# A change to a kernel

A Trainium2 kernel in Tile. Each change is traced through the code before it is run; then its result is given, and at the end why.

## The inputs

From the reference program:

~~~python
D_MODEL = 1024
BATCH = 1
SEQ = 1024
DEPTH = 1
CHUNK = 64
Q_BLOCK = 128
HEAD_DIM = 64
MIX_WIDTH = D_MODEL
A_WIDTH = MIX_WIDTH // 2
B_WIDTH = MIX_WIDTH - A_WIDTH
A_HEADS = A_WIDTH // HEAD_DIM
B_HEADS = B_WIDTH // HEAD_DIM
KV_LATENT = 128
IDX_HEADS = 4
IDX_DIM = 32
TOPK_MAX = 256
NUM_BUCKETS = 32
MAX_DISTANCE = 128
ROPE_BASE = 10000.0
RMS_EPS = 1e-6
GN_EPS = 1e-5
FFN_HIDDEN = ((-(-(8 * D_MODEL) // 3) + 255) // 256) * 256
IN_SIZES = [A_WIDTH, KV_LATENT, IDX_HEADS * IDX_DIM, IDX_DIM, IDX_HEADS,
            B_WIDTH, B_WIDTH, B_WIDTH, B_WIDTH]
IN_WIDTH = sum(IN_SIZES)
IN_OFFSETS = [int(o) for o in np.cumsum(IN_SIZES)[:-1]]
kernel_name = "hybrid_dsa_retention_chunk_causal"
_drawn_inputs = setup_inputs
def setup_inputs(seed: int = 0) -> dict:
    key = jax.random.key(seed)
    ks = jax.random.split(key, 20)
    f32 = jnp.float32
    def nrm(k, shape, fan_in):
        return jax.random.normal(k, shape, f32) * fan_in ** -0.5
    def gain(k, shape):
        return 1.0 + 0.02 * jax.random.normal(k, shape, f32)
    return {
        "x": jax.random.normal(ks[0], (BATCH, SEQ, D_MODEL), f32),
        "norm1_w": gain(ks[1], (DEPTH, D_MODEL)),
        "w_in": nrm(ks[2], (DEPTH, D_MODEL, IN_WIDTH), D_MODEL),
        "q_norm_w": gain(ks[3], (DEPTH, HEAD_DIM)),
        "k_norm_w": gain(ks[4], (DEPTH, HEAD_DIM)),
        "kv_norm_w": gain(ks[5], (DEPTH, KV_LATENT)),
        "w_uk": nrm(ks[6], (DEPTH, KV_LATENT, HEAD_DIM), KV_LATENT),
        "w_uv": nrm(ks[7], (DEPTH, KV_LATENT, HEAD_DIM), KV_LATENT),
        "rel_bias": 0.1 * jax.random.normal(ks[8], (NUM_BUCKETS, A_HEADS), f32),
        "ret_gn_w": gain(ks[9], (DEPTH, B_WIDTH)),
        "ret_gn_b": 0.02 * jax.random.normal(ks[10], (DEPTH, B_WIDTH), f32),
        "w_out": nrm(ks[11], (DEPTH, MIX_WIDTH, D_MODEL), MIX_WIDTH),
        "norm2_w": gain(ks[12], (DEPTH, D_MODEL)),
        "w_gate": nrm(ks[13], (DEPTH, D_MODEL, FFN_HIDDEN), D_MODEL),
        "w_up": nrm(ks[14], (DEPTH, D_MODEL, FFN_HIDDEN), D_MODEL),
        "w_down": nrm(ks[15], (DEPTH, FFN_HIDDEN, D_MODEL), FFN_HIDDEN),
    }
def setup_inputs(seed=0):
    import zlib
    import numpy as np
    out = dict(_drawn_inputs(seed))
    spreads = {}
    factors = {'q_norm_w': 8.0,
     'k_norm_w': 8.0,
     'kv_norm_w': 8.0,
     'rel_bias': 8.0,
     'ret_gn_w': 31.586,
     'ret_gn_b': 29.857,
     'norm2_w': 13.065}
    for name, (base, spread) in spreads.items():
        noise = np.random.default_rng([zlib.crc32(name.encode()), seed]).standard_normal(out[name].shape)
        drawn = base * np.exp(spread * noise) if base else spread * noise
        out[name] = __import__('jax').numpy.asarray(drawn.astype(out[name].dtype))
    for name, factor in factors.items():
        out[name] = (out[name] * factor).astype(out[name].dtype)
    return out
~~~

## The kernel

This version passes the check below. Parts that the changes do not touch are left out, as marked.

~~~python
import numpy as np
import concourse.bass as bass
import concourse.tile as tile
from concourse import mybir
F32 = mybir.dt.float32
F32R = mybir.dt.float32r
BF16 = mybir.dt.bfloat16
U32 = mybir.dt.uint32
AF = mybir.ActivationFunctionType
OP = mybir.AluOpType
AX = mybir.AxisListType
PSUM = bass.MemoryType.PSUM
S, D = 1024, 1024
NB = 8
KT = 8
H = 8
DH = 64
TOPK = 256
FFN = 2816
NH = FFN // 128
RMS_EPS = 1e-6
GN_EPS = 1e-5
C_Q, C_C, C_QB, C_KB, C_VB, C_GB = 0, 512, 804, 1316, 1828, 2340
NEG = -1.0e30
BIG = 3.0e38
SUB = 2
# ... lines 27 to 46 left out
    bits = np.tile((np.uint32(1) << np.arange(32, dtype=np.uint32))[None, :], (128, 1))
    eye = np.eye(128, dtype=f)
# ... lines 49 to 65 left out
def extent(v):
    lo = v.offset % v.ap[0][0] if v.ap[0][0] else 0
# ... lines 68 to 81 left out
class Thread:
    def __init__(self, limit, lanes, gate):
        self.limit, self.lanes, self.gate, self.queue, self.active = limit, lanes, gate, [], []
    def fill(self):
        while self.queue and len(self.active) < self.lanes:
            self.active.append(self.queue.pop(0))
        return self.active
class Layer:
    def __init__(self, tc, a, out, stack):
        self.tc, self.nc, self.a, self.out = tc, Engines(self, tc.nc), a, out
        self.clock = {"tensor": 0.0}
        self.busy = {"vector": [], "scalar": [], "gpsimd": []}
        self.issued_at, self.at, self.floor, self.issued = 0.0, 0.0, 0.0, 0
        self.written, self.touched, self.rings = {}, {}, {}
        self.x = a["x"][0]
        self.w_in, self.w_out = a["w_in"][0], a["w_out"][0]
# ... lines 98 to 103 stand in the diff
        ring.append(t[:].tensor.name)
        if len(ring) > bufs:
            self.written[ring[-1]] = [(0, 1 << 30, self.touched.get(ring[-1 - bufs], 0.0), "")]
        return t
    def pd(self, n=512):
        return self.new(self.ps, [128, 512], F32, "d", self.nd)[:, :n]
    def pt(self, n=512):
# ... lines 111 to 122 stand in the diff
        return self.new(self.per, [128, n], dt, tag, bufs)
    def first_loads(self):
        nc, a = self.nc, self.a
        self.half = self.sb([128, 16], tag="half")
        nc.vector.memset(self.half, -0.5)
        nc.scalar.activation(self.small(2, "ss2")[:, 0:1], self.half[:, 0:1], AF.Square)
        self.x_load(0, (nc.sync, nc.sync))
        self.n1 = self.sb([128, KT], tag="n1")
        nc.sync.dma_start(self.n1, a["n1"])
        warm = self.junk()
        nc.vector.memset(warm, 0.0)
        p = self.pd()
        for _ in range(WARM):
            nc.tensor.matmul(p, warm[:, :128], warm[:, :512], start=True, stop=True)
        self.x_load(1, (nc.scalar, nc.scalar))
# ... lines 138 to 147 left out
        self.eye = self.sb([128, 128], tag="eye")
# ... lines 149 to 163 left out
    def constants2(self):
        nc, a = self.nc, self.a
        self.cos = self.st([128, NB, 32], tag="cos")
        self.sin = self.st([128, NB, 32], tag="sin")
        nc.scalar.dma_start(self.cos, a["cos"])
        nc.scalar.dma_start(self.sin, a["sin"])
        self.causal = self.st([128, 128], tag="causal")
        nc.scalar.dma_start(self.causal, a["causal"])
        self.gnw = self.st([128, 512], tag="gnw")
        self.gnb = self.st([128, 512], tag="gnb")
        nc.scalar.dma_start(self.gnw, a["ret_gn_w"].to_broadcast([128, 512]))
        nc.scalar.dma_start(self.gnb, a["ret_gn_b"].to_broadcast([128, 512]))
# ... lines 176 to 190 stand in the diff
            nc.vector.tensor_tensor(bias[:, h:h + 4], bias[:, h:h + 4], far[:, h:h + 4, None].to_broadcast([128, 4, 256]),
                                    op=OP.subtract)
            if h == 4:
                nc.vector.memset(bias[0:64, :, 192:256], NEG)
                self.bias = bias
            yield
    def rsqrt(self, out, ssum, eps, more=None):
        nc = self.nc
        w = ssum.shape[1]
        t = self.small(16, "rq")[:, :w]
        if more is None:
            nc.vector.tensor_scalar(t, ssum, eps, None, op0=OP.add)
        else:
            nc.vector.tensor_scalar(t, ssum, more, eps, op0=OP.add, op1=OP.add)
        nc.gpsimd.tensor_tensor(out, t, self.half[:, :w], op=OP.pow)
    def wpair(self):
        return (self.sb([128, 2336], F32R, tag="whi", bufs=2), self.sb([128, 2336], F32R, tag="wlo", bufs=2))
    def chunk(self, parts, n):
        step = 4 if n <= 256 else 2
# ... lines 210 to 214 left out
    def pieces(self, loads, step, n, rows):
        nc = self.nc
        first, self.warm = not self.warm, True
        hi, lo = self.wpair()
        hi = hi[:, :rows * n].rearrange("p (k n) -> p k n", n=n)
        lo = lo[:, :rows * n].rearrange("p (k n) -> p k n", n=n)
        def fill():
            late = None
            for i, parts in enumerate(loads):
                if late:
# ... lines 225 to 231 stand in the diff
                    o += w
                ks = slice(i * step, i * step + step)
                sub = step // SUB if step % SUB == 0 else step
                for k0 in range(0, step, sub):
                    ks = slice(i * step + k0, i * step + k0 + sub)
                    if late:
                        late()
                    if first and i == 0:
                        nc.vector.tensor_copy(hi[:, ks, :], raw[:, k0:k0 + sub, :])
                    else:
                        nc.scalar.activation(hi[:, ks, :], raw[:, k0:k0 + sub, :], AF.Copy)
                    late = lambda ks=ks, raw=raw, k0=k0: nc.vector.tensor_tensor(
                        lo[:, ks, :], raw[:, k0:k0 + sub, :], hi[:, ks, :].bitcast(F32), op=OP.subtract)
# ... lines 245 to 250 stand in the diff
        hi = self.Thi[:, ks, slot, :]
        self.nc.scalar.activation(hi, v, AF.Copy)
        self.nc.vector.tensor_tensor(self.Tlo[:, ks, slot, :], v, hi.bitcast(F32), op=OP.subtract)
    def transpose_in(self, src, slot, g, scale=None):
        nc = self.nc
        p = self.pt()
# ... lines 257 to 262 left out
    def scale_in(self, p, slot, g, scale):
        nc = self.nc
        for k in range(4):
            kk = 4 * g + k
            nc.scalar.activation(self.Thi[:, kk, slot, :], p[:, k * 128:k * 128 + 128], AF.Identity,
                                 scale=scale[:, kk:kk + 1])
        for k in range(4):
            kk = 4 * g + k
            nc.vector.scalar_tensor_tensor(self.Tlo[:, kk, slot, :], p[:, k * 128:k * 128 + 128],
# ... lines 272 to 278 stand in the diff
            self.at = self.clock["tensor"] + 4.0
            self.go("root", self.x_weigh(b))
    def x_weigh(self, b):
        for g in range(2):
            x = self.xr[b][g].rearrange("p (k n) -> p k n", n=128)
            self.nc.vector.tensor_tensor(x, x, self.n1[:, 4 * g:4 * g + 4, None].to_broadcast([128, 4, 128]), op=OP.mult)
# ... lines 285 to 287 left out
    def x_block(self, b):
        nc = self.nc
        self.until(lambda: b < 4 or b in self.weighed, "root")
        for g in range(2):
            if b < 4:
                self.scale_in(self.xr[b][g], b, g, self.n1)
            else:
                self.split_in(self.xr[b][g], b % 4, g)
        if 4 <= b < NB - 2:
            self.x_load(b + 2, (nc.scalar, nc.scalar))
    def x_stats(self, b):
        nc = self.nc
        x = [self.ma[2 * (b % 2) + s] for s in range(2)]
        for s in range(2):
            nc.sync.dma_start(x[s], self.x[b * 128:(b + 1) * 128, 512 * s:512 * s + 512])
        yield
        ss = self.small(2, "ss2")
        for s in range(2):
            nc.scalar.activation(self.waste(512), x[s], AF.Square, scale=D ** -0.5, accum_out=ss[:, s:s + 1])
        self.rsqrt(self.rstd[:, b:b + 1], ss[:, 0:1], RMS_EPS, ss[:, 1:2])
        self.rooted.add(b)
        yield
        nc.vector.tensor_scalar(self.rsh[:, b:b + 1], self.rstd[:, b:b + 1], 0.5, None, op0=OP.mult)
        nc.vector.tensor_scalar(self.sqk[:, b, :], self.sqk[:, b, :], self.rstd[:, b:b + 1], None, op0=OP.mult)
        self.scaled.add(b)
        yield
    def stats(self, b):
        job = self.x_stats(b)
        self.at = self.clock["tensor"]
        next(job)
        self.go("root", job)
    def token_major(self, p, slot, w):
        nc = self.nc
        hi, lo = w
        for k in range(KT):
# ... lines 323 to 325 left out
            self.tick()
    def post_idx(self, b, p):
        nc = self.nc
        self.until(lambda: b in self.rooted and self.keyed >= b - 2, "root", "key")
        self.until(lambda: b < 6 or b - 4 in self.scored, "key", "sel")
        ci = self.st([128, 292], tag="ci", bufs=2)
# ... lines 332 to 338 stand in the diff
        nc = self.nc
        ss = self.small(2, "ssc")
        rc = self.small(2, "rc")
        nc.scalar.activation(self.waste(128), ci[:, :128], AF.Square, accum_out=ss[:, 0:1])
        self.rsqrt(rc[:, 0:1], ss[:, 0:1], 128 * RMS_EPS)
        pc = self.pt(128)
        nc.tensor.transpose(pc, ci[:, 0:128], self.eye)
        ct = self.st([128, 128], tag="ct", bufs=2)
        nc.scalar.activation(ct, pc, AF.Identity, scale=self.kvw)
# ... lines 348 to 351 left out
        nc.scalar.activation(kv, pk, AF.Identity, scale=rc[:, 0:1])
# ... lines 353 to 370 left out
        nc.scalar.activation(self.ikT[:, c], ptr[:, 128:256], AF.Copy)
        nc.vector.tensor_tensor(self.ikT[64:128, c], ptr[64:128, 128:256], self.ikT[64:128, c].bitcast(F32),
                                op=OP.subtract)
        self.keyed = b
        yield
    def post_q(self, b, c, p):
# ... lines 377 to 383 stand in the diff
        nc.scalar.activation(sq, q, AF.Square)
        ss = self.small(4, "ssq")
        nc.vector.tensor_reduce(ss, sq.rearrange("p (h d) -> p h d", d=DH), axis=AX.X, op=OP.add)
        self.rsqrt(self.rq[:, b, 4 * c:4 * c + 4], ss, DH * RMS_EPS)
        self.qready.add((b, c))
    def post_qk(self, b, pr, p):
# ... lines 390 to 392 left out
        for u in range(4):
            col = (0 if u < 2 else 8) + 2 * pr + (u % 2)
            nc.scalar.activation(z[:, u * 64:u * 64 + 64], p[:, u * 64:u * 64 + 64], AF.Identity,
                                 scale=self.sqk[:, b, col:col + 1])
        z4 = z.rearrange("p (u s d) -> p u s d", s=2, d=32)
        t = self.st([128, 256], tag="t1", bufs=2)
        t4 = t.rearrange("p (u s d) -> p u s d", s=2, d=32)
# ... lines 400 to 418 left out
        nc.scalar.activation(sg, p, AF.Tanh, scale=self.rsh[:, b:b + 1])
# ... lines 420 to 422 left out
        while (b, c) not in self.normed:
# ... lines 424 to 428 left out
    def retention(self, i, b, pr, r, v):
# ... lines 430 to 447 left out
        py = self.pt(256)
        st = self.state[:, pr, :]
# ... lines 450 to 462 left out
            self.mb[b] = self.mtile("mb", b)
# ... lines 464 to 485 left out
        nc.vector.tensor_tensor(yf, yf, self.gnw[:, c], op=OP.mult)
        nc.vector.tensor_tensor(yf, yf, self.gnb[:, c], op=OP.add)
        self.normed.add((b, pr // 2))
        yield
    def scores(self, b):
        nc = self.nc
# ... lines 492 to 498 stand in the diff
        self.scored.add(b)
# ... lines 500 to 520 stand in the diff
                    nc.vector.tensor_scalar(s, rl, self.iw[:, b, 0:1], 0.0, op0=OP.mult, op1=OP.add)
                else:
                    nc.vector.scalar_tensor_tensor(s, rl, self.iw[:, b, h:h + 1], s, op0=OP.mult, op1=OP.add)
                yield
        nc.vector.memset(sc[0:64, n - 64:n], -BIG)
    def topk(self, bs):
# ... lines 527 to 535 left out
        for i, b in enumerate(bs):
            junk = self.junk()
            n = (b + 1) * 128
            nc.vector.tensor_scalar(junk[:, :n], self.sc[b], 0.0, 0.0, op0=OP.is_ge, op1=OP.add,
                                    accum_out=cnt[:, i:i + 1])
# ... lines 541 to 546 left out
        for bit in range(30, -1, -1):
            for i, b in enumerate(bs):
                nc.scalar.activation(self.junk()[:, :(b + 1) * 128], self.sc[b], AF.Sign, bias=cd[:, i:i + 1].bitcast(F32),
                                     accum_out=cnt[:, i:i + 1])
# ... lines 551 to 563 left out
        for i, b in enumerate(bs):
            nc.vector.tensor_scalar(self.junk()[:, :(b + 1) * 128], self.sc[b], t[:, i:i + 1], 0.0, op0=OP.is_gt, op1=OP.add,
                                    accum_out=cnt[:, i:i + 1])
# ... lines 567 to 569 left out
        for i, b in enumerate(bs):
# ... lines 571 to 583 left out
            nc.vector.tensor_scalar(self.sc[b], c, -NEG, NEG, op0=OP.mult, op1=OP.add)
            yield
    def attention(self, b):
        nc = self.nc
        n = (b + 1) * 128
        near = min(n, 256)
# ... lines 590 to 596 stand in the diff
        nc.vector.tensor_tensor(qd.rearrange("p (h d) -> p h d", d=DH), self.q[b].rearrange("p (h d) -> p h d", d=DH),
                                self.rq[:, b, :, None].to_broadcast([128, H, DH]), op=OP.mult)
        yield
        p = self.pt()
        for hp in range(H // 2):
            nc.tensor.transpose(p[:, hp * 128:hp * 128 + 128], qd[:, hp * 128:hp * 128 + 128], self.eye)
        pv = p.rearrange("p (h n) -> p h n", n=128)
        dst = qT.rearrange("p (h s n) -> p h s n", s=2, n=128)
        half = [slice(64 * s, 64 * s + 64) for s in range(2)]
        for s in range(2):
            nc.scalar.activation(dst[half[s], :, s, :], pv[half[s]], AF.Identity, scale=self.qw[half[s]])
        for s in range(2):
            nc.vector.scalar_tensor_tensor(dst[half[1 - s], :, s, :], pv[half[s]], self.qw[half[s]],
                                           dst[half[s], :, s, :].bitcast(F32), op0=OP.mult, op1=OP.subtract)
        yield
        self.qused.add(b)
        nm = self.small(16, "nm", bufs=2)
        sums = self.small(8, "sums", bufs=2)
        last = None
# ... lines 616 to 622 stand in the diff
            for s in range(2):
                h = 2 * hp + s
                pl = self.new(self.ps, [128, self.lmax], F32, "l", 1)[:, :n]
                for c0 in range(0, n, 512):
                    w = min(512, n - c0)
                    for i, kk in enumerate((self.kkhi, self.kklo)):
# ... lines 629 to 645 left out
            todo = None
            for j0 in range(0, b + 1, 2):
                nj = min(2, b + 1 - j0)
                p = self.pt(nj * 256)
                for j in range(nj):
# ... lines 651 to 658 stand in the diff
                    self.pv(b, pa, *todo)
                todo = (j0, nj, ph, plo)
                self.busyL = j0 + nj <= b
                yield
            self.pv(b, pa, *todo)
# ... lines 664 to 670 stand in the diff
        p = self.pt()
        for hp in range(H // 2):
            nc.tensor.transpose(p[:, hp * 128:hp * 128 + 128], wide[:, hp * 128:hp * 128 + 128], self.eye)
        nc.vector.tensor_tensor(self.ma[b], self.ma[b], p, op=OP.mult)
        yield
        self.done.add(b)
# ... lines 677 to 683 stand in the diff
            c = slice(128 * hp, 128 * hp + 128)
            nc.vector.tensor_tensor(self.ma[b][low, c], pa[low, 0:128], t[low], op=OP.add)
            nc.vector.tensor_tensor(self.ma[b][high, c], pa[high, 128:256], t[high], op=OP.add)
        return add
    def pv(self, b, pa, j0, nj, ph, plo):
# ... lines 689 to 692 left out
    def select(self, bs):
        for b in bs:
            while b >= 4 and b - 2 not in self.done:
                yield
            yield from self.scores(b)
        yield from self.topk(bs)
        self.selected.update(bs)
    def charge(self, name, op, args, kw):
# ... lines 701 to 709 left out
        elif name in ("scalar", "sync"):
# ... lines 711 to 718 left out
        for v in aps:
            lo, hi = extent(v)
# ... lines 721 to 731 left out
        self.at = max(self.at, end)
# ... lines 733 to 754 left out
    def go(self, name, gen):
        self.threads[name].queue.append([gen, self.at])
    def step(self, th, job):
        n = self.issued
        back, self.at = self.at, job[1]
# ... lines 760 to 763 left out
    def tick(self):
        for th in self.threads.values():
            more = True
            while more:
                more = False
                for job in list(th.fill()):
                    now = self.clock["tensor"]
                    if job[1] + th.gate <= now and self.backlog() <= th.limit and self.step(th, job):
                        more = True
# ... lines 773 to 777 left out
    def drain(self, *names):
        idle = lambda: not any(self.threads[n].queue or self.threads[n].active for n in names)
        self.until(idle, *(names if names == ("w",) else self.threads))
    def evacuate(self):
        self.at = self.clock["tensor"]
    def plan(self):
        gu = lambda j: lambda: self.chunk([(self.w_gate, 128 * j, 128), (self.w_up, 128 * j, 128)], 256)
        col = lambda parts, n: lambda: self.chunk(parts, n)
        row = lambda r, g, c: lambda: self.chunk_rows(self.w_down, 128 * r, g, 512 * c)
        for half in range(2):
            for kind, parts, n in self.in_plan(half):
                yield col(parts, n)
        for half in range(2):
# ... lines 791 to 798 stand in the diff
        if self.wnext is None:
            self.wnext, fill = next(self.wplan)()
            self.go("w", fill)
        self.drain("w")
        w = self.wnext
        f = next(self.wplan, None)
        if f:
            self.wnext, fill = f()
            self.at = self.clock["tensor"]
            self.go("w", fill)
        return w
    def in_plan(self, half):
        kinds = {"q": C_Q, "v": C_VB, "g": C_GB}
        plan = [("idx", [(self.w_in, C_C, 292)], 292)]
        for kind, i in PLAN[half]:
            if kind == "qk":
                parts = [(self.w_in, C_QB + 128 * i, 128), (self.w_in, C_KB + 128 * i, 128)]
            else:
                parts = [(self.w_in, kinds[kind] + 256 * i, 256)]
            plan.append(((kind, i), parts, 256))
        return plan
    def in_proj(self, half, hook, start):
        bs = [4 * half + i for i in range(4)]
        plan = self.in_plan(half)
        for i, (kind, _, n) in enumerate(plan):
# ... lines 824 to 852 left out
                    self.post_g(b, kind[1], p)
            if i in start:
                start[i]()
    def out_prep(self, b):
# ... lines 857 to 868 stand in the diff
            for b in bs:
                p = self.pd(256)
                self.token_major(p, b % 4, w)
                xs = self.x1[b][c // 2][:, 256 * (c % 2):256 * (c % 2) + 256]
# ... lines 873 to 880 stand in the diff
        nc = self.nc
        x1 = self.x1[b]
        ss = self.small(2, "ss2")
        rs = self.small(1, "rs2", bufs=2)
        for s in range(2):
            nc.scalar.activation(self.waste(512), x1[s], AF.Square, accum_out=ss[:, s:s + 1])
        self.rsqrt(rs, ss[:, 0:1], D * RMS_EPS, ss[:, 1:2])
        xn = self.sb([128, 1024], tag="wraw", bufs=3)
# ... lines 889 to 894 stand in the diff
            hh = self.st([128, 4, 512], F32R, tag="hh", bufs=1)
            hl = self.st([128, 4, 512], F32R, tag="hl", bufs=1)
            for j in range(g):
                hi, lo = self.weights()
                ps = [self.pd(), self.pd()]
# ... lines 900 to 911 left out
                th = self.st([128, 512], tag="th")
                nc.scalar.activation(th, ps[0], AF.Tanh, scale=0.5)
                nc.vector.scalar_tensor_tensor(th, th, 1.0, ps[0], op0=OP.add, op1=OP.mult)
                nc.vector.tensor_tensor(th, th, ps[1], op=OP.mult)
                nc.scalar.activation(hh[:, j, :], th, AF.Copy, scale=0.5)
# ... lines 917 to 941 stand in the diff
        self.Tlo = self.sb([128, KT, 4, 128], F32R, tag="Tlo")
        self.rstd = self.sb([128, NB], tag="rstd")
# ... lines 944 to 953 stand in the diff
        self.groups = [(0, 4), (4, 4), (8, 4), (12, 4), (16, 4), (20, 2)]
        self.made = self.kept = self.gates = self.gated = 0
        self.normed, self.qready, self.qused, self.scored = set(), set(), set(), set()
# ... lines 957 to 1004 stand in the diff
def build(tc, a, out):
    from contextlib import ExitStack
    with ExitStack() as stack:
        Layer(tc, a, out, stack).run()
# ... lines 1009 to 1024 left out
~~~

## The check

Each version is built for the chip and then run in the instruction-level simulator with its race detector on. The run must end, and the outputs must be finite and agree with the reference within bounds. A version can fail by a data race, a semaphore race, a deadlock, NaN or inf, wrong values, a read of memory that it has not written, or a refusal by the build. The simulator fills memory that was never written with NaN and refuses most reads of bytes that still belong to an earlier tile. Tile gives a tile its slot at its first write; tiles of one tag take their slots in the order in which the code first writes them, while other ready work may be reordered; a deadlock over slots is found when the kernel is built.

## Change 1, to the kernel above

~~~diff
--- before.py
+++ after.py
@@ -98,6 +98,7 @@
         self.w_gate, self.w_up, self.w_down = a["w_gate"][0], a["w_up"][0], a["w_down"][0]
         pool = lambda n, **k: stack.enter_context(tc.tile_pool(name=n, **k))
         self.per = pool("per", bufs=1)
+        self.early = None
     def new(self, pool, shape, dt, tag, bufs):
         t = pool.tile(shape, dt, tag=tag, name=tag, bufs=bufs)
         ring = self.rings.setdefault(tag, [])
@@ -111,12 +112,14 @@
         return self.new(self.ps, [128, 512], F32, "t", self.nt)[:, :n]
     def sb(self, shape, dt=F32, tag=None, bufs=1):
         return self.new(self.per, shape, dt, tag, bufs)
+    def at_(self, shape, dt=F32, tag=None, bufs=1):
+        return self.new(self.early, shape, dt, tag, bufs)
     def st(self, shape, dt=F32, tag=None, bufs=1):
         return self.new(self.stage, shape, dt, tag, bufs)
     def L(self, n):
         return self.st([128, self.lmax], tag="L", bufs=2)[:, :n]
     def junk(self):
-        return self.sb([128, 1024], BF16, tag="junk")
+        return self.at_([128, 1024], BF16, tag="junk")
     def waste(self, n):
         return self.sb([128, 512], BF16, tag="waste")[:, :n]
     def small(self, n, tag, dt=F32, bufs=4):
@@ -176,15 +179,15 @@
         self.n2 = self.sb([128, KT], tag="n2")
         nc.scalar.dma_start(self.n2, a["norm2_w"].rearrange("o (k p) -> p (o k)", p=128))
         nc.vector.tensor_scalar(self.n2, self.n2, D ** 0.5, None, op0=OP.mult)
-        self.bits = self.sb([128, 32], U32, tag="bits")
+        self.bits = self.at_([128, 32], U32, tag="bits")
         nc.scalar.dma_start(self.bits, a["bits"])
         self.big = self.sb([128, 1], tag="big")
         nc.vector.memset(self.big, BIG)
     def bias_tables(self):
         nc, a = self.nc, self.a
-        far = self.sb([128, 8], tag="far")
+        far = self.at_([128, 8], tag="far")
         nc.scalar.dma_start(far, a["rel_bias"][15:16, :].to_broadcast([128, 8]))
-        bias = self.sb([128, H, 256], tag="bias")
+        bias = self.at_([128, H, 256], tag="bias")
         nc.scalar.dma_start(bias, a["near"])
         yield
         for h in (0, 4):
@@ -225,7 +228,7 @@
                     late()
                     late = None
                 tag, bufs = ("sc", 2) if first and i == 3 else ("wraw", 3)
-                raw = self.sb([128, 1024], tag=tag, bufs=bufs)[:, :step * n].rearrange("p (k n) -> p k n", n=n)
+                raw = (self.at_ if tag == "sc" else self.sb)([128, 1024], tag=tag, bufs=bufs)[:, :step * n].rearrange("p (k n) -> p k n", n=n)
                 o = 0
                 for src, w in parts:
                     nc.sync.dma_start(raw[:, :, o:o + w], src.rearrange("(k p) n -> p k n", p=128))
@@ -245,6 +248,54 @@
                     yield
             late()
         return (hi, lo), fill()
+    def quad(self, pr, n):
+        got = self.quads.setdefault(pr, [])
+        while len(got) < n and pr < NH // 2:
+            r, c = divmod(len(got), 2)
+            q = self.st([128, 2, 4, 128], tag="quad", bufs=6)
+            for u, w in enumerate((self.w_gate, self.w_up)):
+                self.nc.sync.dma_start(q[:, u], w[512 * c:512 * c + 512, 256 * pr + 128 * r:256 * pr + 128 * r + 128]
+                                       .rearrange("(k p) n -> p k n", p=128))
+            got.append(q)
+        return got
+    def factor(self, pr, m):
+        nc = self.nc
+        q = self.quad(pr, 4)
+        if m == 0:
+            self.quad(pr + 1, 2)
+        new = lambda: self.st([128, 2, 4, 128], tag="S", bufs=2)
+        add = lambda out, a, b, op: nc.vector.tensor_tensor(out, a, b, op=op)
+        if m == 2:
+            self.s1, self.s2 = new(), new()
+            add(self.s1, q[2], q[3], OP.add)
+            add(self.s2, self.s1, q[0], OP.subtract)
+            return self.s2
+        if m == 3:
+            return self.s1
+        if m == 4:
+            s3 = new()
+            add(s3, q[0], q[2], OP.subtract)
+            return s3
+        if m == 5:
+            add(self.s2, q[1], self.s2, OP.subtract)
+            return self.s2
+        return q[{0: 0, 1: 1, 6: 3}[m]]
+    def chunk_parts(self, items):
+        nc = self.nc
+        hi, lo = [t[:, :1024 * len(items)].rearrange("p (i u k n) -> p i u k n", u=2, k=4, n=128) for t in self.wpair()]
+        def fill():
+            late = None
+            for i, (pr, m) in enumerate(items):
+                src = self.factor(pr, m)
+                if late:
+                    late()
+                nc.scalar.activation(hi[:, i], src, AF.Copy)
+                late = lambda i=i, src=src: nc.vector.tensor_tensor(lo[:, i], src, hi[:, i].bitcast(F32), op=OP.subtract)
+                if m in (5, 6):
+                    self.quad(pr + 1, m - 2)
+                yield
+            late()
+        return (hi, lo), fill()
     def split_in(self, src, slot, g):
         v = src.rearrange("p (k n) -> p k n", n=128)
         ks = slice(4 * g, 4 * g + 4)
@@ -272,7 +323,7 @@
                                            scale[:, kk:kk + 1], self.Thi[:, kk, slot, :].bitcast(F32),
                                            op0=OP.mult, op1=OP.subtract)
     def x_load(self, b, queues):
-        xr = self.xr[b] = [self.sb([128, 512], tag="mb_", bufs=8) for _ in range(2)]
+        xr = self.xr[b] = [self.at_([128, 512], tag="mb_", bufs=8) for _ in range(2)]
         for s in range(2):
             queues[s].dma_start(xr[s], self.a["xt"][b, :, 512 * s:512 * s + 512])
         if b >= 4:
@@ -332,7 +383,7 @@
         nc.scalar.activation(ci, p, AF.Identity, scale=self.rstd[:, b:b + 1])
         nc.vector.tensor_scalar(self.iw[:, b, :], ci[:, 288:292], 0.5, None, op0=OP.mult)
         if b >= 2:
-            self.iq[b] = self.sb([128, 128], tag="iq", bufs=4)
+            self.iq[b] = self.at_([128, 128], tag="iq", bufs=4)
             nc.vector.tensor_copy(self.iq[b], ci[:, 128:256])
         self.go("key", self.keys(b, ci))
     def keys(self, b, ci):
@@ -377,7 +428,7 @@
         nc = self.nc
         if c == 0:
             self.until(lambda: b < 4 or b - 4 in self.qused, *self.threads)
-            self.q[b] = self.sb([128, 512], tag="q", bufs=4)
+            self.q[b] = self.at_([128, 512], tag="q", bufs=4)
         q = self.q[b][:, c * 256:(c + 1) * 256]
         nc.scalar.activation(q, p, AF.Identity, scale=self.rstd[:, b:b + 1])
         sq = self.st([128, 256], tag="t1", bufs=2)
@@ -492,7 +543,7 @@
         n = (b + 1) * 128
         while self.keyed < b:
             yield
-        dup = self.sb([128, 512], tag="rl", bufs=2)
+        dup = self.at_([128, 512], tag="rl", bufs=2)
         nc.vector.tensor_copy(dup.rearrange("p (h r d) -> p h r d", r=4, d=32),
                               self.iq[b].rearrange("p (h d) -> p h d", d=32)[:, :, None, :].to_broadcast([128, 4, 4, 32]))
         yield
@@ -500,21 +551,21 @@
         pq = self.pt()
         for h in range(4):
             nc.tensor.transpose(pq[:, h * 128:h * 128 + 128], dup[:, h * 128:h * 128 + 128], self.eye)
-        iqT = self.sb([128, 512], F32R, tag="iqT", bufs=1)
+        iqT = self.at_([128, 512], F32R, tag="iqT", bufs=1)
         nc.scalar.activation(iqT, pq, AF.Copy)
         for r0 in (32, 96):
             r = slice(r0, r0 + 32)
             nc.vector.tensor_tensor(iqT[r], pq[r], iqT[r].bitcast(F32), op=OP.subtract)
         yield
         yield
-        sc = self.sb([128, 1024], tag="sc", bufs=2)[:, :n]
+        sc = self.at_([128, 1024], tag="sc", bufs=2)[:, :n]
         self.sc[b] = sc
         for c0 in range(0, n, 512):
             w = min(512, n - c0)
             for h in range(4):
                 p = self.pt(w)
                 nc.tensor.matmul(p, iqT[:, h * 128:h * 128 + 128], self.ikT[:, c0:c0 + w], start=True, stop=True)
-                rl = self.sb([128, 512], tag="rl", bufs=2)[:, :w]
+                rl = self.at_([128, 512], tag="rl", bufs=2)[:, :w]
                 nc.scalar.activation(rl, p, AF.Relu, scale=32 ** -0.5)
                 s = sc[:, c0:c0 + w]
                 if h == 0:
@@ -590,7 +641,7 @@
         far = n - near
         while self.bias is None or b >= 2 and b not in self.selected:
             yield
-        qT = self.sb([128, 1024], F32R, tag="qT", bufs=1)
+        qT = self.at_([128, 1024], F32R, tag="qT", bufs=1)
         while not {(b, 0), (b, 1)} <= self.qready:
             yield
         qd = self.L(512)
@@ -616,7 +667,7 @@
         for hp in range(H // 2):
             bias = self.bias[:, 2 * hp:2 * hp + 2, 256 - near:]
             if b >= 2:
-                mb = self.sb([128, 2, 256], tag="mb")
+                mb = self.at_([128, 2, 256], tag="mb")
                 nc.vector.tensor_tensor(mb, bias, self.sc[b][:, None, far:n].to_broadcast([128, 2, near]), op=OP.add)
                 bias = mb
             Ls = []
@@ -651,8 +702,8 @@
                     for s in range(2):
                         nc.tensor.transpose(p[:, (2 * j + s) * 128:(2 * j + s + 1) * 128],
                                             Ls[s][:, (j0 + j) * 128:(j0 + j + 1) * 128], self.eye)
-                ph = self.sb([128, 512], F32R, tag="ph", bufs=2)[:, :nj * 256]
-                plo = self.sb([128, 512], F32R, tag="plo", bufs=2)[:, :nj * 256]
+                ph = self.at_([128, 512], F32R, tag="ph", bufs=2)[:, :nj * 256]
+                plo = self.at_([128, 512], F32R, tag="plo", bufs=2)[:, :nj * 256]
                 nc.scalar.activation(ph, p, AF.Copy)
                 nc.vector.tensor_tensor(plo, p, ph.bitcast(F32), op=OP.subtract)
                 if todo:
@@ -664,7 +715,7 @@
             last = self.heads_out(b, hp, pa)
         rec = self.small(8, "rec", bufs=2)
         nc.vector.reciprocal(rec, sums)
-        wide = self.sb([128, 512], tag="rl", bufs=2)
+        wide = self.at_([128, 512], tag="rl", bufs=2)
         nc.scalar.activation(wide.rearrange("p (h d) -> p h d", d=DH), rec[:, :, None].to_broadcast([128, H, DH]), AF.Copy)
         yield
         last()
@@ -677,7 +728,7 @@
     def heads_out(self, b, hp, pa):
         nc = self.nc
         low, high = slice(0, 64), slice(64, 128)
-        t = self.sb([128, 128], tag="oT")
+        t = self.at_([128, 128], tag="oT")
         nc.scalar.activation(t[low], pa[high, 0:128], AF.Copy)
         nc.scalar.activation(t[high], pa[low, 128:256], AF.Copy)
         def add():
@@ -791,8 +842,13 @@
             for c in range(4):
                 yield col([(self.w_out, 256 * c, 256)], 256)
             for j0, g in self.groups:
-                for j in range(g):
-                    yield gu(j0 + j)
+                if half == 0:
+                    for j in range(g):
+                        yield gu(j0 + j)
+                else:
+                    parts = [(j0 // 2 + i, m) for i in range(g // 2) for m in range(7)]
+                    for i in range(0, len(parts), 2):
+                        yield lambda i=i, parts=parts: self.chunk_parts(parts[i:i + 2])
                 for c in range(2):
                     yield row(j0, g, c)
     def weights(self):
@@ -857,12 +913,12 @@
         nc = self.nc
         self.split_in(self.ma[b], b % 4, 0)
         self.transpose_in(self.mb[b], b % 4, 1)
-        self.x1[b] = [self.mtile("ma", b), self.mtile("mb", b)]
-        for s in range(2):
-            nc.sync.dma_start(self.x1[b][s], self.x[b * 128:(b + 1) * 128, 512 * s:512 * s + 512])
-    def out_proj(self, half):
-        nc = self.nc
-        bs = [4 * half + i for i in range(4)]
+    def x1_load(self, b, tiles):
+        self.x1[b] = tiles
+        for s in range(2):
+            self.nc.sync.dma_start(self.x1[b][s], self.x[b * 128:(b + 1) * 128, 512 * s:512 * s + 512])
+    def out_proj(self, bs, norm):
+        nc = self.nc
         late = []
         for c in range(4):
             w = self.weights()
@@ -873,8 +929,8 @@
                 self.evacuate()
                 nc.vector.tensor_tensor(xs, p, xs, op=OP.add)
                 if c == 3:
-                    late.append(self.norm2(b))
-                    if b % 4 in (1, 2, 3):
+                    late.append(norm(b))
+                    if len(late) > 1:
                         late.pop(0)()
         return late
     def norm2(self, b):
@@ -889,6 +945,117 @@
         for s in range(2):
             nc.vector.tensor_scalar(xn[:, 512 * s:512 * s + 512], x1[s], rs, None, op0=OP.mult)
         return lambda: [self.transpose_in(xn[:, 512 * g:512 * g + 512], b % 4, g, self.n2) for g in range(2)]
+    def norm2s(self, b):
+        nc = self.nc
+        x1 = self.x1[b]
+        ss = self.small(2, "ss2")
+        rs = self.small(1, "rs2", bufs=2)
+        for s in range(2):
+            nc.scalar.activation(self.waste(512), x1[s], AF.Square, scale=D ** -0.5, accum_out=ss[:, s:s + 1])
+        self.rsqrt(rs, ss[:, 0:1], RMS_EPS, ss[:, 1:2])
+        xn = self.sb([128, 1024], tag="wraw", bufs=3)
+        for s in range(2):
+            c = slice(512 * s, 512 * s + 512)
+            nc.vector.scalar_tensor_tensor(xn[:, c], x1[s], rs, self.n2row[:, c], op0=OP.mult, op1=OP.mult)
+        return lambda: self.turned(b, xn)
+    def split_part(self, m, t, src):
+        c = slice(128 * t, 128 * t + 128)
+        self.nc.scalar.activation(self.Phi[:, m, :, c], src, AF.Copy)
+        self.nc.vector.tensor_tensor(self.Plo[:, m, :, c], src, self.Phi[:, m, :, c].bitcast(F32), op=OP.subtract)
+    def turned(self, b, xn):
+        nc = self.nc
+        x = self.st([128, 8, 128], tag="cc", bufs=2)
+        for g in range(2):
+            p = self.pt()
+            for k in range(4):
+                nc.tensor.transpose(p[:, k * 128:k * 128 + 128], xn[:, 512 * g + k * 128:512 * g + k * 128 + 128], self.eye)
+            nc.scalar.activation(x[:, 4 * g:4 * g + 4, :], p.rearrange("p (k n) -> p k n", n=128), AF.Copy)
+        if b < 6:
+            self.xa = x
+            for g in range(2):
+                self.split_part(g, b - 4, x[:, 4 * g:4 * g + 4, :])
+            return
+        (a1, a2), (b1, b2) = [(y[:, 0:4, :], y[:, 4:8, :]) for y in (self.xa, x)]
+        t1, t2, t3, t4 = [self.st([128, 4, 128], tag=n) for n in ("p1", "u2", "u3", "p5")]
+        sub = lambda out, p, q: nc.vector.tensor_tensor(out, p, q, op=OP.subtract)
+        sub(t1, b1, a1)
+        sub(t2, b2, t1)
+        self.split_part(2, b - 6, t2)
+        self.split_part(3, b - 6, t1)
+        sub(t3, b2, b1)
+        self.split_part(4, b - 6, t3)
+        sub(t4, a2, t2)
+        self.split_part(5, b - 6, b2)
+        self.split_part(6, b - 6, t4)
+    def silu(self, gate, up, hh, hl):
+        nc = self.nc
+        th = self.st([128, 512], tag="th")
+        nc.scalar.activation(th, gate, AF.Tanh, scale=0.5)
+        nc.vector.scalar_tensor_tensor(th, th, 1.0, gate, op0=OP.add, op1=OP.mult)
+        nc.vector.tensor_tensor(th, th, up, op=OP.mult)
+        nc.scalar.activation(hh, th, AF.Copy, scale=0.5)
+        nc.vector.scalar_tensor_tensor(hl, th, 0.5, hh.bitcast(F32), op0=OP.mult, op1=OP.subtract)
+    def gate_up(self, part, late, hh, hl):
+        nc = self.nc
+        flat = lambda c: c.rearrange("p i n -> p (i n)")
+        two = lambda p: p.rearrange("p (u n) -> p u n", n=256)
+        keep = lambda name: self.st([128, 2, 256], tag=name)
+        for m in range(7):
+            hi, lo = part()
+            if m in (0, 1, 3):
+                bank = two(self.pd())
+                if m == 0:
+                    X = bank
+                if m == 3:
+                    Z = bank
+            else:
+                bank = Z if m == 5 else X
+            for u in range(2):
+                for k in range(4):
+                    first = m in (0, 1, 3) and u == 0 and k == 0
+                    for i, (w, t) in enumerate(((hi, self.Phi), (hi, self.Plo), (lo, self.Phi))):
+                        nc.tensor.matmul(bank[:, u, :], w[:, u, k, :], t[:, m, k, :], start=first and i == 0,
+                                         stop=(k == 3 and i == 2), skip_group_check=True)
+                    self.tick()
+                if m == 1 and u == 0 and late:
+                    late.pop(0)()
+            self.evacuate()
+            if m == 0:
+                p1 = keep("p1")
+                nc.scalar.activation(p1, X, AF.Copy)
+            elif m == 1:
+                c1 = self.st([128, 2, 2, 256], tag="cc", bufs=2)
+                nc.vector.tensor_tensor(c1[:, :, 0, :], bank, p1, op=OP.add)
+            elif m == 2:
+                u2 = keep("u2")
+                nc.scalar.activation(u2, X, AF.Copy)
+            elif m == 3:
+                p5 = keep("p5")
+                nc.scalar.activation(p5, Z, AF.Copy)
+            elif m == 4:
+                u3 = keep("u3")
+                nc.scalar.activation(u3, X, AF.Copy)
+                c2 = self.st([128, 2, 2, 256], tag="cc", bufs=2)
+                nc.vector.tensor_tensor(c2[:, :, 1, :], u3, p5, op=OP.add)
+            elif m == 5:
+                nc.vector.tensor_tensor(c1[:, :, 1, :], Z, u2, op=OP.add)
+                self.silu(flat(c1[:, 0]), flat(c1[:, 1]), hh[:, 0, :], hl[:, 0, :])
+            else:
+                nc.scalar.activation(c2[:, :, 0, :], X, AF.Copy)
+                self.silu(flat(c2[:, 0]), flat(c2[:, 1]), hh[:, 1, :], hl[:, 1, :])
+    def ffn_fast(self, late):
+        both = [self.sb([128, 4096], F32R, tag=t).rearrange("p (i j n) -> p i j n", i=2, n=512) for t in ("Thi", "Tlo")]
+        for i, (j0, g) in enumerate(self.groups):
+            hh, hl = [t[:, i % 2] for t in both]
+            ready = []
+            def part():
+                if not ready:
+                    hi, lo = self.weights()
+                    ready.extend((hi[:, i], lo[:, i]) for i in range(hi.shape[1]))
+                return ready.pop(0)
+            for pr in range(g // 2):
+                self.gate_up(part, late, hh[:, 2 * pr:2 * pr + 2, :], hl[:, 2 * pr:2 * pr + 2, :])
+            self.down(1, j0, g, hh, hl)
     def ffn(self, half, late, last):
         nc = self.nc
         for j0, g in self.groups:
@@ -917,25 +1084,28 @@
                 nc.vector.scalar_tensor_tensor(hl[:, j, :], th, 0.5, hh[:, j, :].bitcast(F32), op0=OP.mult, op1=OP.subtract)
             if j0 == self.groups[-1][0]:
                 last()
-            for c in range(2):
-                hi, lo = self.weights()
-                for t0 in (0, 2):
-                    ps = [self.pd(), self.pd()]
-                    for js in (range(g - 1), range(g - 1, g)):
-                        for i in range(2):
-                            ts = slice(128 * (t0 + i), 128 * (t0 + i) + 128)
-                            for j in js:
-                                nc.tensor.matmul(ps[i], hh[:, j, ts], hi[:, j, :], start=(j == 0), stop=False)
-                                nc.tensor.matmul(ps[i], hh[:, j, ts], lo[:, j, :], start=False, stop=False)
-                                nc.tensor.matmul(ps[i], hl[:, j, ts], hi[:, j, :], start=False, stop=(j == g - 1))
-                                self.tick()
-                    self.evacuate()
+            self.down(half, j0, g, hh, hl)
+    def down(self, half, j0, g, hh, hl):
+        nc = self.nc
+        for c in range(2):
+            hi, lo = self.weights()
+            for t0 in (0, 2):
+                ps = [self.pd(), self.pd()]
+                for js in (range(g - 1), range(g - 1, g)):
                     for i in range(2):
-                        b = 4 * half + t0 + i
-                        xs = self.x1[b][c]
-                        nc.vector.tensor_tensor(xs, ps[i], xs, op=OP.add)
-                        if j0 == self.groups[-1][0]:
-                            nc.scalar.dma_start(self.out[0, b * 128:(b + 1) * 128, 512 * c:512 * c + 512], xs)
+                        ts = slice(128 * (t0 + i), 128 * (t0 + i) + 128)
+                        for j in js:
+                            nc.tensor.matmul(ps[i], hh[:, j, ts], hi[:, j, :], start=(j == 0), stop=False)
+                            nc.tensor.matmul(ps[i], hh[:, j, ts], lo[:, j, :], start=False, stop=False)
+                            nc.tensor.matmul(ps[i], hl[:, j, ts], hi[:, j, :], start=False, stop=(j == g - 1))
+                            self.tick()
+                self.evacuate()
+                for i in range(2):
+                    b = 4 * half + t0 + i
+                    xs = self.x1[b][c]
+                    nc.vector.tensor_tensor(xs, ps[i], xs, op=OP.add)
+                    if j0 == self.groups[-1][0]:
+                        nc.scalar.dma_start(self.out[0, b * 128:(b + 1) * 128, 512 * c:512 * c + 512], xs)
     def run(self):
         nc = self.nc
         self.Thi = self.sb([128, KT, 4, 128], F32R, tag="Thi")
@@ -944,10 +1114,6 @@
         self.rsh = self.sb([128, NB], tag="rsh")
         self.iw = self.sb([128, NB, 4], tag="iw")
         self.rq = self.sb([128, NB, 8], tag="rq8")
-        self.V = self.sb([128, NB, 128], F32R, tag="V")
-        self.kkhi = self.sb([128, 1024], F32R, tag="kkhi")
-        self.kklo = self.sb([128, 1024], F32R, tag="kklo")
-        self.ikT = self.sb([128, 1024], F32R, tag="ikT")
         self.q, self.sc, self.ma, self.mb, self.v, self.mv_, self.iq, self.x1 = {}, {}, {}, {}, {}, {}, {}, {}
         self.xr, self.bias = {}, None
         self.threads = {n: Thread(*v) for n, v in THREADS.items()}
@@ -957,48 +1123,69 @@
         self.busyL = self.warm = False
         self.rooted, self.scaled, self.weighed = set(), set(), set()
         self.selected, self.done, self.keyed = set(), set(), -1
-        self.wplan, self.wnext = self.plan(), None
+        self.wplan, self.wnext, self.quads = self.plan(), None, {}
         self.body()
     def body(self):
         nc = self.nc
-        with self.tc.tile_pool(name="s12", bufs=1, reuse_waits="tile") as self.stage, \
-                self.tc.tile_pool(name="p12", bufs=1, space=PSUM, reuse_waits="tile") as self.ps:
-            self.nd, self.nt = 3, 4
-            self.state = self.st([128, 4, 128], tag="state")
-            nc.vector.memset(self.state, 0.0)
-            self.lmax = 512
-            self.first_loads()
+        from contextlib import ExitStack
+        sbuf = lambda n: self.tc.tile_pool(name=n, bufs=1, reuse_waits="tile")
+        psum = lambda n: self.tc.tile_pool(name=n, bufs=1, space=PSUM, reuse_waits="tile")
+        with sbuf("early") as self.early:
+            with sbuf("s12") as self.stage, psum("p12") as self.ps:
+                self.first_stages()
+            with sbuf("s34") as self.stage, psum("p34") as self.ps:
+                self.nd, self.nt = 3, 3
+                self.lmax = 1024
+                for b in range(4, NB):
+                    self.ma[b] = self.mtile("ma", b)
+                    self.go("att", self.attention(b))
+                late = self.out_proj(range(4), self.norm2)
+                self.ffn(0, late, lambda: (self.drain("sel", "att"), [self.out_prep(b) for b in range(4, NB)]))
+        with sbuf("s5") as self.stage, psum("p5") as self.ps:
+            self.nd, self.nt = 6, 2
+            for b in range(4, NB):
+                self.x1_load(b, [self.st([128, 512], tag="x1", bufs=8) for _ in range(2)])
+            self.Phi = self.st([128, 7, 4, 256], F32R, tag="Phi")
+            self.Plo = self.st([128, 7, 4, 256], F32R, tag="Plo")
+            self.n2row = self.st([128, 1024], tag="S", bufs=2)
+            nc.scalar.dma_start(self.n2row, self.a["norm2_w"].to_broadcast([128, 1024]))
+            late = self.out_proj((4, 6, 5, 7), self.norm2s)
+            self.ffn_fast(late)
+    def first_stages(self):
+        nc = self.nc
+        self.kkhi = self.at_([128, 1024], F32R, tag="kkhi")
+        self.kklo = self.at_([128, 1024], F32R, tag="kklo")
+        self.ikT = self.at_([128, 1024], F32R, tag="ikT")
+        self.V = self.at_([128, NB, 128], F32R, tag="V")
+        self.nd, self.nt = 3, 4
+        self.state = self.st([128, 4, 128], tag="state")
+        nc.vector.memset(self.state, 0.0)
+        self.lmax = 512
+        self.first_loads()
+        for b in range(4):
+            self.ma[b] = self.mtile("ma", b)
+        def tables():
+            self.constants2()
+            for b in range(4, NB):
+                self.go("root", self.x_stats(b))
+            self.go("bias", self.bias_tables())
+            self.go("sel", self.select([2, 3]))
+            for b in range(4, NB):
+                self.go("sel", self.select([b]))
+        def begin():
             for b in range(4):
-                self.ma[b] = self.mtile("ma", b)
-            def tables():
-                self.constants2()
-                for b in range(4, NB):
-                    self.go("root", self.x_stats(b))
-                self.go("bias", self.bias_tables())
-                self.go("sel", self.select([2, 3]))
-                for b in range(4, NB):
-                    self.go("sel", self.select([b]))
-            def begin():
-                for b in range(4):
-                    self.go("att", self.attention(b))
-            self.in_proj(0, lambda b: self.x_block(b + 4), {0: tables, 1: begin})
-            self.in_proj(1, lambda b: (self.drain("ret", "att"), self.out_prep(b - 4)), {})
-        with self.tc.tile_pool(name="s34", bufs=1, reuse_waits="tile") as self.stage, \
-                self.tc.tile_pool(name="p34", bufs=1, space=PSUM, reuse_waits="tile") as self.ps:
-            self.nd, self.nt = 3, 3
-            self.lmax = 1024
-            for b in range(4, NB):
-                self.ma[b] = self.mtile("ma", b)
                 self.go("att", self.attention(b))
-            late = self.out_proj(0)
-            self.ffn(0, late, lambda: (self.drain("sel", "att"), [self.out_prep(b) for b in range(4, NB)]))
-            late = self.out_proj(1)
-            self.ffn(1, late, lambda: None)
+        def prep(b):
+            self.drain("ret", "att")
+            self.out_prep(b)
+            self.x1_load(b, [self.mtile("ma", b), self.mtile("mb", b)])
+        self.in_proj(0, lambda b: self.x_block(b + 4), {0: tables, 1: begin})
+        self.in_proj(1, lambda b: prep(b - 4), {})
     def mtile(self, kind, b):
         if kind == "mb":
-            return self.sb([128, 512], tag="mb_", bufs=8)
+            return self.at_([128, 512], tag="mb_", bufs=8)
         if b < 4:
-            return self.sb([128, 512], tag="maA", bufs=4)
+            return self.at_([128, 512], tag="maA", bufs=4)
         return self.st([128, 512], tag="maB", bufs=4)
 _INS = ["x", "norm1_w", "w_in", "q_norm_w", "k_norm_w", "kv_norm_w", "w_uk", "w_uv", "rel_bias",
         "ret_gn_w", "ret_gn_b", "w_out", "norm2_w", "w_gate", "w_up", "w_down"]
~~~

### Trace

1. The hunks, in order.
   - `self.early = None`, and `at_` allocates from `self.early`. `junk`, `bits`, `far`, `bias`, `mb_`, `iq`, `q`, `rl`, `iqT`, `sc`, `qT`, `mb`, `ph`, `plo`, `oT`, `maA`, `V`, `kkhi`, `kklo` and `ikT` move there.
   - `quad`, `factor`, `chunk_parts`: weight blocks (tag "quad", 6 slots), sums (tag "S", 2 slots), splits into `whi`/`wlo`.
   - `plan`: half 1 yields pairs of the seven factors instead of gate/up columns.
   - `out_prep` loses the residual load, which becomes `x1_load`. `out_proj` takes a block list and a norm function.
   - `norm2s`, `split_part`, `turned`: token factors in `Phi`/`Plo`, with temporaries in tags "cc" (2 slots), "p1", "u2", "u3", "p5" (1 each).
   - `silu`, `gate_up`, `ffn_fast`: seven products per pair of hidden blocks. Tags "p1", "u2", "p5", "u3", "cc" are used again. `hh`/`hl` lie in tags "Thi"/"Tlo".
   - `down` is split out of `ffn`. `run` adds `quads`. `body` opens pool `early`, then s12, s34, s5; PSUM in p5 is 6 + 2 banks.

2. Pool moves. `body` enters `sbuf("early")` before `first_stages`, which calls `first_loads` and so `junk`. Printed users of `at_` tags (`scores`, `attention`, `x_load` and `bias_tables` among them) run in stages inside that `with`. The last attention work is drained by the hook of `ffn(0, ...)`, also inside. `pieces` takes tag "sc" from `at_` only for `first and i == 3`, the first chunk. No use of `early` after it closes is printed.

3. Are the seven products correct? `divmod(len(got), 2)` gives q0=A11, q1=A12, q2=A21, q3=A22 (r = hidden block, c = K half). Factors: m0 A11, m1 A12, m2 S2=A21+A22-A11, m3 S1=A21+A22, m4 A11-A21, m5 A12-S2, m6 A22. Token factors: a1, a2, T2=b2-T1, T1=b1-a1, b2-b1, b2, a2-T2. X holds P1, then P1+P6, then +P7, then minus P4 by the sign of a2-T2. Z holds P5, then P5+P3. Outputs: P1+P2, Z+u2, X after m6, u3+p5. All four are the Winograd sums, with tokens 4,5 | 6,7 in column order. The algebra closes.

4. PSUM flags. `start` is true only for u=0, k=0, i=0 of m 0, 1 and 3. The Trainium skill's PSUM page says such a matmul clears the bits of the whole 2 KiB bank over the quadrants written; u=1 columns then overwrite, and later products add. Bank X is 512 fp32, one bank. Three `pd` tiles per call against six slots leaves X and Z alive. This closes.

5. Quads: pr 0 takes four and `self.quad(1, 2)` two, filling six. At m=5, `self.quad(pr + 1, 3)` needs a slot; q0 and q2 had their last use at m=4. At m=6 the fourth takes another. For an odd pair the chunk is (pr,3),(pr,4): `s3 = new()` is written before `late()` reads s1. The "S" slots hold s1 and s2, so s3 waits for that read; the read needs s1 and its hi part and not s3, so it can go first. No circle.

6. n2row takes one "S" slot. Its readers are in `norm2s`, all issued in `out_proj` before the chunk holding m=2 is filled. Closed.

7. What does `late` hold on entry to `ffn_fast`? Order is (4, 6, 5, 7), with a pop when `len(late) > 1`. Block 4: length 1. Block 6: length 2, pop `turned(4)`. Block 5: pop `turned(6)`. Block 7: pop `turned(5)`. One remains, `turned(7)`. Phi[0] and Phi[1] need only blocks 4 and 5, so m=0 and m=1 have data, and `late.pop(0)()` at `m == 1 and u == 0` precedes m=2. The data order closes; the slots are the next question.

8. First call of `gate_up`, in code order:
   - end of m=0: `p1 = keep("p1")`, written by `nc.scalar.activation(p1, X, AF.Copy)`. It takes the only "p1" slot; the earlier holder, t1 of `turned(6)`, is finished.
   - inside m=1: `turned(7)`. `x = self.st([128, 8, 128], tag="cc", bufs=2)`. The "cc" writers so far are x4, x6, x5, x7. x4 and x6 had their last readers in `turned(6)`, so x5 (as `self.xa`) and x7 hold both slots.
   - still in `turned(7)`: t1 in tag "p1", first written by `sub(t1, b1, a1)`, which reads x7 and x5.
   - end of m=1: `c1 = self.st([128, 2, 2, 256], tag="cc", bufs=2)`, written by `nc.vector.tensor_tensor(c1[:, :, 0, :], bank, p1, op=OP.add)`.

9. Can t1 get its slot? It is the second tile in a one-slot tag after the kept p1, which is freed only after its last reader, the c1 add. Can the c1 add run? It needs a "cc" slot, and both are held: x5 until `sub(t1, b1, a1)` and `sub(t4, a2, t2)` have read it, x7 until `sub(t1, b1, a1)` and others have. Those subtractions wait for t1's slot. So t1 waits for p1's release, that waits for the c1 add, the add waits for x5 or x7, and both wait for t1.

10. Does reordering break it? Within tag "p1" the first writes keep code order, so the kept p1 comes before t1. Within "cc", c1 comes after x7. Could c1 take a slot before x7? That order forbids it. Could a third "cc" slot be free? `bufs=2` in all three requests. Is "p1" deeper? `keep` and `turned` both use the default `bufs=1` of `st`. The circle holds on every schedule.

11. Remaining places. `Thi`/`Tlo` are reallocated after the token-major readers are issued; `turned(7)` touches only Phi and Plo. Space in s5: quad 24576 + S 8192 + x1 16384 + Phi and Plo 57344 + cc 8192 + four temporaries 8192 + th 2048 = 124928 bytes. The large `per` tags: Thi and Tlo 32768, whi and wlo 37376, wraw 12288 = 82432. Together 207360, against about 212,800 (about 208 KiB); small constants and statistics must fit in about 5,400, and some of their lines are left out, so the total cannot be formed exactly. `c1` as `tensor_tensor` has one PSUM input; the other sums do too.

12. Weighing: the algebra, flags, quads and token data hold; space is tight and not settled by the printed lines. The slot circle among p1, c1, x5/x7 and t1 is certain, on the first pair of the fast half. The build should meet this circle while giving out slots: a deadlock is forecast.

Verdict before the run: it deadlocks (chance of passing: 4 in 100).

### Result

The version deadlocked.

~~~text
DeadlockException: Deadlock detected!
Tile p1_11789 (needed by I-11793, InstTensorTensor from kernel.py::76) is waiting for a slot of tag 'p1' (without tag= or offset=, a tile's tag is its name) of pool 's5' (bufs=1); all of that tag's slots are held by p1_11761.
Tile cc_11819 (needed by I-11820, InstTensorTensor from kernel.py::76) is waiting for a slot of tag 'cc' (without tag= or offset=, a tile's tag is its name) of pool 's5' (bufs=2); all of that tag's slots are held by cc_11710, cc_11776.
Tile quad_11922 (needed by I-11923, InstDMACopy from kernel.py::76) is waiting for a slot of tag 'quad' (without tag= or offset=, a tile's tag is its name) of pool 's5' (bufs=6); all of that tag's slots are held by quad_11507, quad_11510, quad_11513, quad_11835, quad_11901, quad_11919.
Tile whi_11889 (needed by I-11900, InstActivation from kernel.py::76) is waiting for a slot of tag 'whi' (without tag= or offset=, a tile's tag is its name) of pool 'per' (bufs=2); all of that tag's slots are held by whi_11729, whi_11824.
Tile wraw_12267 (needed by I-12268, InstDMACopy from kernel.py::76) is waiting for a slot of tag 'wraw' (without tag= or offset=, a tile's tag is its name) of pool 'per' (bufs=3); all of that tag's slots are held by wraw_12171, wraw_12202, wraw_12246.
Tile S_12038 (needed by I-12039, InstTensorTensor from kernel.py::76) is waiting for a slot of tag 'S' (without tag= or offset=, a tile's tag is its name) of pool 's5' (bufs=2); all of that tag's slots are held by S_12004, S_12005.
If the tiles on a line above must be live at the same time, raise bufs= for their tag or give some of them another tag.
  line 1208, in kernel: with tile.TileContext(nc) as tc:
~~~

## Trying a fix

Step 9 found it: `p1_11789` is t1 of `turned(7)`, blocked by the kept `p1_11761`; `cc_11819` is c1, blocked by x5 and x7, `cc_11710` and `cc_11776`. `turned(7)` must precede the kept p1 in code order, which costs no space.

~~~diff
--- before.py
+++ after.py
@@ -1018,5 +1018,5 @@
                                          stop=(k == 3 and i == 2), skip_group_check=True)
                     self.tick()
-                if m == 1 and u == 0 and late:
+                if m == 0 and u == 1 and late:
                     late.pop(0)()
             self.evacuate()
~~~

Block 7's temporaries now take "p1", "u2", "u3" and "p5" before any kept product, and x5 and x7 can be released without c1. The queued "whi", "quad", "S" and "wraw" requests should then drain, since their holders have readers that do not wait on them. No byte is added, but the s5 total was already near 208 KiB, and the values of the seven products have not been checked by a run. These risks remain moderate. Chance of passing: 77 in 100.

The patched version passed the check.

The run confirms that the build now orders the kernel and that the values agree; the patched version was not run on a chip. The patch cures the circle. It gives up only the place of block 7's transposes inside m=1: they now follow m=0's matmuls. "must precede" in the cause is too strong, since a free tag for t1 would also break it. "the s5 total" near 208 KiB is s5 plus `per`; s5 alone is 124928 bytes.

## Why change 1 failed

The rule is in the check text: a slot is taken at the first write, and tiles of one tag are first written in code order. A tile whose first write comes inside the life of another tile of its one-slot tag therefore waits for that tile's last reader, and that reader may not depend on the newcomer. Before the change, the function that `norm2` returned called `transpose_in` with the second norm's gain, and its printed lines take no tile of "p1" or "cc"; some lines of `transpose_in` are left out.

On a chip. The build stops while the instructions are being ordered, so no program exists and nothing reaches a chip.

On a chip. The build stops while the instructions are being ordered, so no program exists and nothing reaches a chip.

The trace in hindsight. Steps 8 to 10 decided it.

Step 11 is false at "`turned(7)` touches only Phi and Plo": it also writes `x` in "cc" and t1 to t4 in "p1", "u2", "u3" and "p5", as step 8 itself uses.

Step 11's sum of 207360 bytes recounts correctly, leaving about 5,400. The patched version adds no tile and was built, so the space suffices.

Step 11 is also false at "the other sums do too": `nc.vector.tensor_tensor(c2[:, :, 1, :], u3, p5, op=OP.add)` reads two SBUF tiles and no PSUM, which is allowed and harmless here.

Step 5's "No circle" holds: the patched version leaves the "S" and "quad" code as it was and passes, so those lines of the message were downstream.

To carry over. When a deferred function is called between the first write and last read of a kept tile, list the tags it shares with that tile and its reader's output, and follow the slot waits in first-write order.
